# A change to a kernel

A Trainium2 kernel in raw Bass. Each change is traced through the code before it is run; then its result is given, and at the end why.

## The inputs

From the reference program:

~~~python
D_MODEL = 2048
BATCH = 1
SEQ = 256
DEPTH = 1
DEC_BATCH = 8
DEC_SEQ = 8
PAST_LEN = 2048
PAGE_SIZE = 128
ATT_HEADS = 8
HEAD_DIM = 128
D_ATT = ATT_HEADS * HEAD_DIM
D_CONV = D_MODEL - D_ATT
CONV_WIDTH = 3
DIL_PAIRS = ((128, 1), (512, 4), (2048, 16))
ATT_WINDOW = max(w for w, _ in DIL_PAIRS)
BAND_BLOCK = 128
ROPE_THETA = 10000.0
PEER_HEADS = 8
N_SUBKEYS = 128
N_EXPERTS = N_SUBKEYS * N_SUBKEYS
PEER_KEY_DIM = 256
PEER_TOPK = 16
PEER_TOKEN_BLOCK = 128
PLE_DIM = 256
DEEPNORM_ALPHA = (2.0 * DEPTH) ** 0.25
DEEPNORM_BETA = (8.0 * DEPTH) ** -0.25
LN_EPS = 1e-5
kernel_name = "hymba_dilated_conv_peer_decoder_step"
_drawn_inputs = setup_inputs
def setup_inputs(seed: int = 0) -> dict:
    key = jax.random.key(seed)
    ks = jax.random.split(key, 24)
    nrm = lambda k, shape, s: jax.random.normal(k, shape, jnp.float32) * s
    n_buf = min(ATT_WINDOW, PAST_LEN)
    d_in = 3 * D_ATT + 3 * D_CONV
    return {
        "x_prompt": nrm(ks[0], (BATCH, SEQ, D_MODEL), 1.0),
        "x_sample": nrm(ks[1], (DEC_BATCH, DEC_SEQ, D_MODEL), 1.0),
        "state_attn_k": nrm(ks[2], (DEPTH, DEC_BATCH, n_buf, ATT_HEADS, HEAD_DIM), 1.0),
        "state_attn_v": nrm(ks[3], (DEPTH, DEC_BATCH, n_buf, ATT_HEADS, HEAD_DIM), 1.0),
        "state_conv": nrm(ks[4], (DEPTH, DEC_BATCH, CONV_WIDTH - 1, D_CONV), 1.0),
        "p_prompt": nrm(ks[5], (DEPTH, BATCH, SEQ, PLE_DIM), 1.0),
        "p_sample": nrm(ks[6], (DEPTH, DEC_BATCH, DEC_SEQ, PLE_DIM), 1.0),
        "w_in": nrm(ks[7], (DEPTH, D_MODEL, d_in), D_MODEL ** -0.5),
        "w_conv": nrm(ks[8], (DEPTH, CONV_WIDTH, D_CONV), CONV_WIDTH ** -0.5),
        "w_out": nrm(ks[9], (DEPTH, D_MODEL, D_MODEL), D_MODEL ** -0.5 * DEEPNORM_BETA),
        "ln1_g": 1.0 + nrm(ks[10], (DEPTH, D_MODEL), 0.01),
        "ln1_b": nrm(ks[11], (DEPTH, D_MODEL), 0.01),
        "peer_wq": nrm(ks[12], (DEPTH, D_MODEL, PEER_HEADS * PEER_KEY_DIM), D_MODEL ** -0.5),
        "peer_subkeys": nrm(ks[13], (DEPTH, 2, N_SUBKEYS, PEER_KEY_DIM // 2), (PEER_KEY_DIM // 2) ** -0.5),
        "peer_u": nrm(ks[14], (DEPTH, N_EXPERTS, D_MODEL), D_MODEL ** -0.5),
        "peer_v": nrm(ks[15], (DEPTH, N_EXPERTS, D_MODEL), DEEPNORM_BETA),
        "ln2_g": 1.0 + nrm(ks[16], (DEPTH, D_MODEL), 0.01),
        "ln2_b": nrm(ks[17], (DEPTH, D_MODEL), 0.01),
        "ple_gate": nrm(ks[18], (DEPTH, D_MODEL, D_MODEL), D_MODEL ** -0.5),
        "ple_proj": nrm(ks[19], (DEPTH, PLE_DIM, D_MODEL), PLE_DIM ** -0.5),
    }
def setup_inputs(seed=0):
    import zlib
    import numpy as np
    out = dict(_drawn_inputs(seed))
    spreads = {}
    factors = {}
    for name, (base, spread) in spreads.items():
        noise = np.random.default_rng([zlib.crc32(name.encode()), seed]).standard_normal(out[name].shape)
        drawn = base * np.exp(spread * noise) if base else spread * noise
        out[name] = __import__('jax').numpy.asarray(drawn.astype(out[name].dtype))
    for name, factor in factors.items():
        out[name] = (out[name] * factor).astype(out[name].dtype)
    return out
~~~

## The kernel

This version passes the check below. Parts that the changes do not touch are left out, as marked.

~~~python
import concourse.bass as bass
from concourse import mybir
from contextlib import ExitStack
D = 2048
HEADS, DH = 8, 128
DA = HEADS * DH
DC = D - DA
TP, NB, NS = 256, 8, 8
TS = NB * NS
N = TS + TP
PAST = 2048
KT = D // 128
SCALE = float(DH) ** -0.5
ALPHA = 2.0 ** 0.25
EPS = 1e-5
TILES = [(0, TS), (TS, 128), (TS + 128, 128)]
# ... lines 17 to 19 left out
CW = 512
KP = 4
PPC = KT // KP
GA, RA = 96, 8
OLD = 16 * GA
GB, RB = 128, 4
K_PARTS = (8, 16, 24)
# ... lines 27 to 33 stand in the diff
BLOCKS = sum(p[2] for p in PHASES)
T_ALL = [(t, g, (4 * t + g) % 8) for t in range(3) for g in range(4)]
T_LAST = [(t, g, g + (0 if t else 4)) for t in (1, 2, 0) for g in range(4)]
SCORES = ([(1, g, 4 * (g % 2)) for g in range(4)] + [(2, g, 4 + g) for g in range(4)] +
          [(0, g, g) for g in range(4)])
T_ROUNDS = [(T_ALL, 8), (T_ALL, 8), (T_LAST, 4)]
def decoder_step(nc, x_p, x_s, st_k, st_v, st_c, p_p, p_s, w_in, w_conv, w_out, ln1_g, ln1_b,
# ... lines 41 to 49 left out
    ds = bass.ds
    KB = 1024
# ... lines 52 to 55 left out
    kst = st_k.rearrange("a b n h d -> (a b) n (h d)")
    vst = st_v.rearrange("a b n h d -> (a b) n (h d)")
    oks = o_ks.rearrange("a b n h d -> (a b) n (h d)")
    ovs = o_vs.rearrange("a b n h d -> (a b) n (h d)")
# ... lines 60 to 62 left out
    win_v, wout_v, wq_v, wg_v, wple_v = map(wiew, (w_in, w_out, wq, w_gate, w_ple))
# ... lines 64 to 69 left out
    def at(name, shape, dt, off):
        used.append(name)
        return nc.alloc_sbuf_tensor_at(name, shape, dt, offset=BASE + off)
    raw = at("w_raw", [128, 2, KP, CW], f32, 0)
    whi = at("w_hi", [128, 2, KP, CW], f32r, 16 * KB)
    wlo = at("w_lo", [128, 2, KP, CW], f32r, 32 * KB)
    ka = at("keys_old", [GA, RA, DA], f32, 0)
    kb = at("keys_last", [GB, RB, DA], f32, 32 * KB)
    zrows = at("conv_rows_out", [2 + 2 * NB, DC], f32, 0)
# ... lines 79 to 81 left out
    qkv_p = at("qkv_prompt", [128, 2, 3 * DA], f32, 48 * KB)
    ubuf = at("conv_u", [128, 8, ZW], f32, 72 * KB)
    zbuf = at("conv_z", [128, 8, ZW], f32, 72 * KB + 8 * ZW * 4)
    crow = at("conv_state_rows", [2 * NB, DC], f32, 72 * KB)
    va = at("values_old", [GA, RA, DA], f32, 48 * KB)
    vb = at("values_last", [GB, RB, DA], f32, 80 * KB)
# ... lines 88 to 94 left out
    graw = at("gate_w_raw", [128, 2, KP, CW], f32, 24 * KB)
    yup = at("expert_sums_upper", [128, D], f32, 48 * KB)
    yhalf = at("expert_sums_half", [TS, D], f32, 56 * KB)
    ghi = at("gate_w_hi", [128, 2, KP, CW], f32r, 64 * KB)
    glo = at("gate_w_lo", [128, 2, KP, CW], f32r, 80 * KB)
    gsig = at("gate_sigmoid", [128, 3, CW], f32, 96 * KB)
    qkv_s = at("qkv_decode", [TS, 3 * DA], f32, 96 * KB)
    qt = at("q_T", [128, HEADS, N], f32, 108 * KB)
    kt_ = at("k_T", [128, HEADS, N], f32, 118 * KB)
    ln2 = at("ln2_gain_bias", [128, 2, D], f32, 112 * KB)
    xt = at("x_tokens", [128, 3, D], f32, 128 * KB)
# ... lines 106 to 118 stand in the diff
    S0 = 184 * KB
    top = at("top_values", [128, NF, TOPK], f32, S0)
    topi = at("top_keys", [128, NF, TOPK], u32, S0 + 1 * KB)
    topf = at("top_keys_f", [128, NF, TOPK], f32, S0 + 2 * KB)
    ctop = at("cand_top", [128, PH, TOPK], f32, S0 + 3 * KB)
    cidx = at("cand_index", [128, PH, TOPK], u32, S0 + 3 * KB + 512)
# ... lines 125 to 151 left out
    ident = small("identity", [128, 128], f32, 4)
    subT = small("subkeys_T", [128, 2, NK], f32, 4)
    cosb = small("rope_cos", [128, 3, DH // 2], f32, 4)
    sinb = small("rope_sin", [128, 3, DH // 2], f32, 4)
    cw = small("conv_weights", [128, 3, 8], f32, 4)
    mx = small("row_max", [128, 4], f32, 4)
# ... lines 158 to 172 left out
    ms_add = small("decode_mask_add", [128, SCOLS], bf16, 2)
    ms_mul = small("decode_mask_mul", [128, SCOLS], bf16, 2)
    mc_add = small("new_mask_add", [128, NB, TS], bf16, 2)
    mc_mul = small("new_mask_mul", [128, NB, TS], bf16, 2)
# ... lines 177 to 186 left out
    with ctx:
        PS = ctx.enter_context(nc.psum_tensor("psum", [128, 8, 512], f32))
        sem = lambda name: ctx.enter_context(nc.semaphore(name))
# ... lines 190 to 203 left out
        k_in = [sem(f"keys_part{i}_in") for i in range(3)]
        v_in, v_used = ([sem(f"values_part{i}_{what}") for i in range(2)] for what in ("in", "used"))
        q_pad, kT_raw, kT_ok = sem("q_pad_ready"), sem("old_kT_psum"), sem("old_kT_copied")
        d_score, d_neg, d_exp, d_prob = sem("d_scores"), sem("d_negmax"), sem("d_exp"), sem("d_probs")
        d_pT, d_pok = sem("d_probs_T"), sem("d_probs_T_ok")
# ... lines 209 to 227 left out
        W_MAIN, W_GATE = (raw, whi, wlo), (graw, ghi, glo)
# ... lines 229 to 231 left out
        def _(sp):
            copies = [0]
            def copy_part(src, dst, b, j):
                n = (PAST - NS) * DA // 128
                s = src[b, NS:PAST, :] if isinstance(b, int) else src[ds(b, 1), NS:PAST, :].rearrange("a n d -> (a n) d")
                o = dst[b, 0:PAST - NS, :] if isinstance(b, int) else dst[ds(b, 1), 0:PAST - NS, :].rearrange("a n d -> (a n) d")
                s = s.rearrange("n d -> (n d)").rearrange("(p m) -> p m", m=n)
                o = o.rearrange("n d -> (n d)").rearrange("(p m) -> p m", m=n)
                sp.dma_start(o[16 * j:16 * j + 16, :], s[16 * j:16 * j + 16, :]).then_inc(kvcopy, 16)
            def copy_batch(src, dst, b, first=0, last=8):
                for j in range(first, last):
                    copy_part(src, dst, b, j)
            def load_piece(view, cols, pc, k, bufs=W_MAIN):
                slot = k % 2
# ... lines 246 to 274 stand in the diff
            for k in range(2):
                load_piece(win_v, slice(0, CW), k, k)
            sp.dma_start(crow[:, :], st_c.rearrange("a b j d -> (a b j) d")).then_inc(c_in, 16)
            sp.dma_start(subn[:, :, :], subkeys.rearrange("a q k c -> k (a q) c")).then_inc(c_in, 16)
            for dst, src in ((cosb, c_cos), (sinb, c_sin), (mp_add, c_mp_add), (mp_mul, c_mp_mul),
                             (ms_add, c_ms_add), (ms_mul, c_ms_mul), (mc_add, c_mc_add),
                             (mc_mul, c_mc_mul), (iota, c_iota)):
# ... lines 282 to 291 stand in the diff
            for b in range(NB):
                sp.dma_start(oks[b, PAST - NS:PAST, :], qkv_s[b * NS:(b + 1) * NS, DA:2 * DA]).then_inc(out_s, 16)
                sp.dma_start(ovs[b, PAST - NS:PAST, :], qkv_s[b * NS:(b + 1) * NS, 2 * DA:3 * DA]).then_inc(out_s, 16)
            sp.wait_ge(zl_out, 1)
            sp.dma_start(o_cp.rearrange("a b j d -> (a b j) d"), zrows[0:2, :]).then_inc(zrow_s, 16)
            sp.dma_start(o_cs.rearrange("a b j d -> (a b j) d"), zrows[2:2 + 2 * NB, :]).then_inc(zrow_s, 16)
            sp.wait_ge(zrow_s, 32)
            def load_k(b):
                bb = ds(b, 1)
                for part, last in enumerate(K_PARTS):
                    if not (isinstance(b, int) and b == 0):
                        sp.wait_ge(kT_raw, (b - 1) * 24 + last)
                    rr = slice(4 * part, 4 * part + 4)
                    if part < 2:
                        sp.dma_start(ka[:, rr, :], kst[bb, 0:OLD, :].rearrange("a (g r) d -> (a g) r d", r=16)[:, rr, :]).then_inc(k_in[part], 16)
                    else:
                        sp.dma_start(kb[:, :, :], kst[bb, OLD:PAST, :].rearrange("a (g r) d -> (a g) r d", r=RB)).then_inc(k_in[part], 16)
            def load_v(b):
                bb = ds(b, 1)
                first = isinstance(b, int) and b == 0
                if not first:
                    sp.wait_ge(v_used[0], b)
                sp.dma_start(va[:, :, :], vst[bb, 0:OLD, :].rearrange("a (g r) d -> (a g) r d", r=16)[:, 0:RA, :]).then_inc(v_in[0], 16)
                if not first:
# ... lines 316 to 353 stand in the diff
            sp.dma_start(ln2[:, 1, :], ln2_b.rearrange("a d -> (a d)").partition_broadcast(128)).then_inc(ln2_in, 16)
            sp.wait_ge(pack_rd, 1)
            for n, s in enumerate([k for k, p in zip(STARTS, PHASES) if p[1] == 0]):
                for half in range(2):
                    sp.dma_start(idx_all[half * TS:(half + 1) * TS, s * TOPK:(s + 4) * TOPK],
                                 idx_s[:, half, :]).then_inc(pack_in, 16)
            sp.dma_start(gates[TS:128, 0, 0:64], gates[0:TS, 0, 64:128]).then_inc(pack_in, 16)
            sp.dma_start(plew[:, :, :], wple_v).then_inc(ple_in, 16)
            sp.dma_start(pnat[:, 1:3, :], pp_v).then_inc(ple_in, 16)
            sp.dma_start(pnat[0:TS, 0, :], ps_v).then_inc(ple_in, 16)
            sp.wait_ge(ple_ok, 12)
            for k in range(2):
                load_piece(wg_v, slice(0, CW), 80 + k, k, W_GATE)
            sp.wait_ge(fold_rd, 1)
            sp.dma_start(yhalf[:, :], yup[TS:128, :]).then_inc(fold_in, 16)
            load_chunks(wg_v, 0, 80, 2, skip=2, bufs=W_GATE)
            for c in range(4):
                sp.wait_ge(fin_ok, c + 1)
                cc = slice(c * CW, (c + 1) * CW)
                sp.dma_start(yp_v[:, :, cc], xt[:, 1:3, cc]).then_inc(out_s, 16)
                sp.dma_start(ys_v[:, cc], xt[0:TS, 0, cc]).then_inc(out_s, 16)
# ... lines 375 to 377 left out
        def _(pool):
            nc.gpsimd.memset(tok[:, :], 0.0).then_inc(g_token, 1)
            def low(pc, slot, bufs):
                pool.wait_ge(w_hi_ready, pc + 1)
                r_, h_, l_ = (b[:, slot, :, :] for b in bufs)
                nc.gpsimd.tensor_tensor(l_, r_, h_.bitcast(f32), ALU.subtract).then_inc(w_lo_ready, 1)
            def lows(first, count, bufs=W_MAIN):
                with pool.Fori(0, count // 2) as i:
                    for slot in range(2):
                        low(i * 2 + (first + slot), slot, bufs)
# ... lines 388 to 397 left out
            for (kind, t, nb), k0 in zip(PHASES, STARTS):
                with pool.Fori(0, nb // 2) as i:
# ... lines 400 to 403 left out
        def _(act):
            A = nc.scalar.activation
            def hi(pc, slot, bufs=W_MAIN):
                act.wait_ge(w_in_s[slot], (pc - slot) * 8 + 16)
                if not (isinstance(pc, int) and pc < 2):
                    act.wait_ge(w_used, pc - 1)
                A(bufs[1][:, slot, :, :], bufs[0][:, slot, :, :], ACT.Copy).then_inc(w_hi_ready, 1)
            def his(first, count):
                with act.Fori(0, count // 2) as i:
                    for slot in range(2):
                        hi(i * 2 + (first + slot), slot)
            def transposed_hi(use, first=0, last=12):
                for n in range(first, last):
# ... lines 417 to 419 left out
                    A(thi[:, 4 * g:4 * g + 4, c0:c0 + r],
                      PS[:, bank, :].rearrange("p (a c) -> p a c", a=4)[:, :, 0:r], ACT.Copy).then_inc(th_ready, 1)
# ... lines 422 to 425 left out
            A(zbuf[:, :, Z0:ZW].rearrange("p f (b j) -> p f b j", b=NB)[:, :, :, 0:2],
              PS[:, 4, 0:128].rearrange("p (f b j) -> p f b j", f=8, b=NB), ACT.Copy).then_inc(small_ok, 1)
            act.wait_ge(small_T, 2)
            A(subT[:, :, :], PS[:, 5, 0:256].rearrange("p (a c) -> p a c", a=2), ACT.Copy).then_inc(small_ok, 1)
# ... lines 430 to 433 left out
            A(zrows[:, :], PS[0:2 + 2 * NB, 0:2, :].rearrange("p a c -> p (a c)"), ACT.Copy).then_inc(zl_out, 1)
            act.wait_ge(conv_m, 1)
            A(thi[:, 8:16, TS:N], ubuf[:, :, 0:TP], ACT.Copy).then_inc(conv_hi, 1)
            for b in range(NB):
                A(thi[:, 8:16, b * NS:(b + 1) * NS], ubuf[:, :, Z0 + 10 * b:Z0 + 10 * b + NS], ACT.Copy).then_inc(conv_hi, 1)
            for j in range(16):
                act.wait_ge(qk_T, j + 1)
                dst = (qt, kt_)[j % 2]
                A(dst[:, j // 2, :], PS[:, 2 + j % 6, 0:N], ACT.Copy).then_inc(qk_ok, 1)
            for h in range(HEADS):
                e = h % 2
                act.wait_ge(s_neg, h + 1)
                A(psm[:, e, 0, :], psm[:, e, 0, :], ACT.Exp, bias=nmx[:, e, 0:1], scale=SCALE)
                A(psm[:, e, 1:3, :], psm[:, e, 1:3, :], ACT.Exp, bias=nmx[:, e, 1:2], scale=SCALE).then_inc(s_exp, 1)
                act.wait_ge(s_pT, h + 1)
                A(ppt[:, e, :, :].rearrange("p a c -> p (a c)"), PS[:, 2 + e, 0:384], ACT.Copy).then_inc(s_pok, 1)
            def key_copies(b):
# ... lines 451 to 469 stand in the diff
            with act.Fori(1, NB) as b:
                key_copies(b)
                prob_copies(b - 1)
                exps(b)
                out_copies(b - 1)
# ... lines 475 to 478 left out
            def layer_norm_root(n):
                act.wait_ge(var_ok, n + 1)
                A(std[:, 0:1], vst_[:, :], ACT.Sqrt).then_inc(std_ok, 1)
# ... lines 482 to 487 left out
            def score_copy(n):
# ... lines 489 to 491 left out
                A(SEL[t][0][0:r, 4 * g:4 * g + 4, :].rearrange("p a c -> p (a c)"), PS[0:r, bank, :], ACT.Copy).then_inc(sc_ok, 1)
            for c in range(4):
                for k in range(PPC):
                    hi(64 + c * PPC + k, k % 2)
# ... lines 496 to 499 left out
            def gate_exp(n, t):
                r = TILES[t][1]
                act.wait_ge(g_sub, n + 1)
                A(gates[0:r, t, :], gates[0:r, t, :], ACT.Exp).then_inc(g_exp, 1)
            def dots_gelu(n, t, w):
                act.wait_ge(dots, n + 1)
                A(hdot[:, t, 0:w], hdot[:, t, 0:w], ACT.Gelu).then_inc(gelu_ok, 1)
# ... lines 507 to 511 left out
            for t in range(3):
                c0, r = TILES[t]
                act.wait_ge(pT_psum, t + 1)
                A(pT[:, :, c0:c0 + r], PS[:, t, 0:256].rearrange("p (a c) -> p a c", a=2)[:, :, 0:r], ACT.Copy).then_inc(pT_ok, 1)
            for n in range(12):
# ... lines 517 to 519 left out
                A(pleo[0:r, t, c * CW:(c + 1) * CW], PS[0:r, n % 4, :], ACT.Copy).then_inc(ple_ok, 1)
# ... lines 521 to 529 left out
            def sigmoids(c, bank):
                act.wait_ge(w_used, c * PPC + 84)
                if not (isinstance(c, int) and c == 0):
                    act.wait_ge(fin_ok, c)
                for t in range(3):
                    r = TILES[t][1]
                    m = A(gsig[0:r, t, :], PS[0:r, bank + t, :], ACT.Sigmoid)
                m.then_inc(sig_ok, 1)
            for c in range(4):
                for k in range(PPC):
                    if c > 0 or k > 1:
                        hi(80 + c * PPC + k, k % 2, W_GATE)
# ... lines 542 to 545 left out
        def _(dve):
            V = nc.vector
            step = [0]
            def link(ins, base=None):
                step[0] += 1
                ins.then_inc(dstep, 1)
                dve.wait_ge(dstep, step[0] if base is None else base + step[0])
# ... lines 553 to 560 left out
            def prompt_out(h):
# ... lines 562 to 564 left out
                V.tensor_tensor(tlo[:, h, TS:N], PS[:, 4 + e, 0:TP], thi[:, h, TS:N].bitcast(f32), ALU.subtract).then_inc(s_po, 1)
            V.memset(zbuf[:, :, 0:2], 0.0).then_inc(z_pad, 1)
            transposed_lo(0)
            with dve.Fori(0, 3) as i:
                for h in range(2):
                    dve.wait_ge(w_used, i * 8 + 4 * (h + 1))
                    for t in range(3):
                        dst = (qkv_s[:, ds(i * DA + h * CW, CW)] if t == 0
# ... lines 573 to 577 left out
            for t in range(3):
                r = TILES[t][1]
                hd = 2 * HEADS
                src = (qkv_s[:, 0:2 * DA] if t == 0 else qkv_p[:, t - 1, 0:2 * DA]).rearrange("p (h d) -> p h d", h=hd)
# ... lines 582 to 599 left out
            for c in range(8, 10):
                dve.wait_ge(w_used, 4 * (c + 1))
                for j in range(4):
                    f = 4 * (c - 8) + j
                    ps = PS[:, 4 * (c % 2) + j, :]
                    V.tensor_tensor(zbuf[:, f, 2:Z0], ps[:, TS:N], ubuf[:, f, TS:N], ALU.mult)
                    m = V.tensor_tensor(zbuf[:, f, Z0:ZW].rearrange("p (b j) -> p b j", b=NB)[:, :, 2:2 + NS],
                                        ps[:, 0:TS].rearrange("p (b s) -> p b s", b=NB),
                                        ubuf[:, f, 0:TS].rearrange("p (b s) -> p b s", b=NB), ALU.mult)
# ... lines 609 to 611 left out
            V.tensor_copy(zl[:, :, 2:2 + 2 * NB].rearrange("p f (b j) -> p f b j", b=NB),
                          zbuf[:, :, Z0:ZW].rearrange("p f (b j) -> p f b j", b=NB)[:, :, :, NS:NS + 2]).then_inc(zl_ready, 1)
            W2 = ZW - 2
            for j in range(3):
                for f in range(8):
                    o = ubuf[:, f, 0:W2]
                    if j == 0:
                        m = V.tensor_scalar(o, zbuf[:, f, 0:W2], cw[:, 0, f:f + 1], None, ALU.mult)
                    else:
                        m = V.scalar_tensor_tensor(out=o, in0=zbuf[:, f, j:j + W2], scalar=cw[:, j, f:f + 1], in1=o,
                                                   op0=ALU.mult, op1=ALU.add)
                link(m)
            for c in range(10, 12):
                dve.wait_ge(w_used, 4 * (c + 1))
                for j in range(4):
                    f = 4 * (c - 10) + j
                    ps = PS[:, 4 * (c % 2) + j, :]
                    V.tensor_tensor(ubuf[:, f, 0:TP], ps[:, TS:N], ubuf[:, f, 0:TP], ALU.mult)
                    o = ubuf[:, f, Z0:ZW].rearrange("p (b j) -> p b j", b=NB)[:, :, 0:NS]
                    m = V.tensor_tensor(o, ps[:, 0:TS].rearrange("p (b s) -> p b s", b=NB), o, ALU.mult)
# ... lines 632 to 635 left out
            V.tensor_tensor(tlo[:, 8:16, TS:N], ubuf[:, :, 0:TP], thi[:, 8:16, TS:N].bitcast(f32), ALU.subtract)
            for b in range(NB):
                cc = slice(b * NS, (b + 1) * NS)
                m = V.tensor_tensor(tlo[:, 8:16, cc], ubuf[:, :, Z0 + 10 * b:Z0 + 10 * b + NS],
                                    thi[:, 8:16, cc].bitcast(f32), ALU.subtract)
            link(m)
            def prompt_max(h):
# ... lines 643 to 646 left out
                V.reduce_max(mx[:, 0:1], w[:, 0:128], AX)
                link(V.reduce_max(mx[:, 1:2], w[:, 128:384], AX))
                V.tensor_scalar(nmx[:, e, :], mx[:, 0:2], -SCALE, None, ALU.mult).then_inc(s_neg, 1)
            prompt_max(0)
            for h in range(HEADS):
                e = h % 2
                w = psm[:, e, :, :].rearrange("p a c -> p (a c)")
                if h + 1 < HEADS:
# ... lines 655 to 659 left out
                for q, (a, b) in enumerate(((0, 128), (128, 384))):
                    m = V.scalar_tensor_tensor(out=w[:, a:b], in0=w[:, a:b], scalar=1.0, in1=mp_mul[:, a:b],
                                               op0=ALU.mult, op1=ALU.mult, accum_out=rs[:, q:q + 1])
                link(m)
                link(V.reciprocal(rs[:, 2:4], rs[:, 0:2]))
                V.tensor_scalar(w[:, 0:128], w[:, 0:128], rs[:, 2:3], None, ALU.mult)
                link(V.tensor_scalar(w[:, 128:384], w[:, 128:384], rs[:, 3:4], None, ALU.mult))
                V.memset(mx[:, 3:4], 0.0).then_inc(s_prob, 1)
                if h > 0:
                    prompt_out(h - 1)
            prompt_out(HEADS - 1)
            V.memset(osb[:, :], 0.0)
            link(V.memset(qpad[:, :, :], 0.0))
            V.memset(mx[:, 1:2], 0.0).then_inc(d_oread, 1)
            def pad_queries(b, ib):
                col = slice(b * NS, (b + 1) * NS) if isinstance(b, int) else ds(b * NS, NS)
                bb = slice(b, b + 1) if isinstance(b, int) else ds(b, 1)
                for h in range(HEADS):
                    V.tensor_scalar(qpad[:, h, (h % 2) * NS:(h % 2 + 1) * NS], qt[:, h, col], 1.0, None, ALU.mult)
                for m_, c_ in ((ms_add, mc_add), (ms_mul, mc_mul)):
                    m = V.tensor_scalar(m_[:, GA * RA:GA * RA + TS], c_[:, bb, :].rearrange("p a c -> p (a c)"),
                                        1.0, None, ALU.mult)
                link(m, ib)
                V.memset(mx[:, 2:3], 0.0).then_inc(q_pad, 1)
            def softmax(b, ib, pad_next=True):
                dve.wait_ge(d_score, b + 1)
                if not (isinstance(b, int) and b == 0):
                    dve.wait_ge(d_pT, b)
                V.tensor_tensor(ssm[:, 0:480], PS[:, 0, 0:480], ms_add[:, 0:480], ALU.add)
                V.tensor_tensor(ssm[:, 480:832], PS[:, 1, 0:352], ms_add[:, 480:832], ALU.add)
                link(V.tensor_tensor(ssm[:, 832:SCOLS], PS[:, 2, :], ms_add[:, 832:SCOLS], ALU.add), ib)
                link(V.reduce_max(mx[:, 0:1], ssm[:, :], AX), ib)
                V.tensor_scalar(nmx[:, 0, 0:1], mx[:, 0:1], -SCALE, None, ALU.mult).then_inc(d_neg, 1)
                dve.wait_ge(d_exp, b + 1)
                link(V.scalar_tensor_tensor(out=ssm[:, :], in0=ssm[:, :], scalar=1.0, in1=ms_mul[:, :],
                                            op0=ALU.mult, op1=ALU.mult, accum_out=rs[:, 0:1]), ib)
                if pad_next:
                    pad_queries(b + 1, ib)
                link(V.reciprocal(rs[:, 1:2], rs[:, 0:1]), ib)
                link(V.tensor_scalar(ssm[:, :], ssm[:, :], rs[:, 1:2], None, ALU.mult), ib)
                V.memset(mx[:, 3:4], 0.0).then_inc(d_prob, 1)
# ... lines 701 to 707 stand in the diff
                V.tensor_tensor(lo_, o, hi_.bitcast(f32), ALU.subtract).then_inc(d_oread, 1)
                dve.wait_ge(d_oread, b + 2)
            pad_queries(0, None)
            softmax(0, None)
            base0, PER = step[0], 7
            with dve.Fori(1, NB - 1) as b:
                step[0] = base0
                ib = (b - 1) * PER
                softmax(b, ib)
                decode_out(b - 1, ib)
                assert step[0] == base0 + PER
            step[0] = base0 + (NB - 2) * PER
            softmax(NB - 1, None, False)
            decode_out(NB - 2, None)
            decode_out(NB - 1, None)
            V.memset(mx[:, 0:4], 0.0).then_inc(att_ok, 1)
            dve.wait_ge(x_in, 16 * 5)
            for c in range(4):
                dve.wait_ge(w_used, 48 + 4 * (c + 1))
                cc = slice(c * CW, (c + 1) * CW)
                for t in range(3):
                    o = xt[0:TILES[t][1], t, cc]
                    m = V.scalar_tensor_tensor(out=o, in0=o, scalar=ALPHA, in1=PS[0:TILES[t][1], 4 * (c % 2) + t, :],
                                               op0=ALU.mult, op1=ALU.add)
# ... lines 732 to 736 left out
            def layer_norm(n, t, gb, stats=True):
# ... lines 738 to 748 left out
                link(V.tensor_scalar(x, x, mv[0:r, 0:1], std[0:r, 1:2], ALU.subtract, ALU.mult))
                link(V.tensor_tensor(x, x, gb[0:r, 0, :], ALU.mult))
# ... lines 751 to 778 left out
            def top_candidates(t, h0=0, h1=PH):
                r = TILES[t][1]
                _, top, topi, topf, ctop, cidx, _, _, _, cand, _ = SEL[t]
                fs = slice(2 * h0, 2 * h1)
# ... lines 783 to 820 left out
            def top_experts(n, t, go=False):
# ... lines 822 to 832 left out
                if go:
                    dve.wait_ge(sc_ok, 12)
                    V.tensor_scalar(idxc[:, 0, :], idx_all[:, 0:TOPK], 0, None, ALU.add).then_inc(idx_st, 1)
                    V.memset(mx[:, 0:1], 0.0).then_inc(g_free, NSLOT)
# ... lines 837 to 862 left out
            def expert_blocks(kind, t, k0, first, pairs, middle=None):
# ... lines 864 to 866 left out
                def pair(i, ib):
                    if kind == "v":
                        link(V.tensor_scalar(ablk[:, :], hdot[:, t, ds(i * 32, 32)], 1.0, None, ALU.mult), ib)
                    for half in range(2):
                        k = i * 2 + (k0 + half)
                        V.tensor_scalar(idxc[:, 1 - half, :], idx_all[:, ds(i * 32 + (k0 + half + 1) * TOPK, TOPK)], 0, None, ALU.add).then_inc(idx_st, 1)
                        for j in range(TOPK):
                            g = ring[:, j % NSLOT, :]
                            c = half * TOPK + j
                            dve.wait_ge(g_in[j % NSLOT], k * 32 + 16 * (j // NSLOT + 1))
                            if kind == "u":
                                V.scalar_tensor_tensor(out=g, in0=g, scalar=1.0, in1=x, op0=ALU.mult, op1=ALU.mult,
                                                       accum_out=hblk[:, c:c + 1]).then_inc(g_free, 1)
                            else:
                                dve.wait_ge(g_free, k * TOPK + (NSLOT + j))
                                V.scalar_tensor_tensor(out=y, in0=g, scalar=ablk[:, c:c + 1], in1=y,
                                                       op0=ALU.mult, op1=ALU.add).then_inc(g_free, 1)
                        dve.wait_ge(g_free, k * TOPK + (NSLOT + TOPK))
                        if half == 0 and middle is not None:
                            middle()
                    if kind == "u":
                        link(V.tensor_scalar(hdot[:, t, ds(i * 32, 32)], hblk[:, :], 1.0, None, ALU.mult), ib)
# ... lines 889 to 900 left out
            for n, ((kind, t, nb), k0) in enumerate(zip(PHASES, STARTS)):
# ... lines 902 to 906 left out
                if n < 2:
# ... lines 908 to 915 left out
                    if nt == 0:
                        V.memset(mx[:, 1:2], 0.0).then_inc(pack_rd, 1)
# ... lines 918 to 931 left out
                if kind == "u":
                    V.memset(mx[:, 3:4], 0.0).then_inc(dots, 1)
            V.tensor_scalar(yup[TS:128, :], PS[TS:128, 4:8, :].rearrange("p a c -> p (a c)"), 1.0, None, ALU.mult).then_inc(fold_rd, 1)
# ... lines 935 to 953 left out
        def _(pe):
            MM, TR = nc.tensor.matmul, nc.tensor.transpose
# ... lines 956 to 983 left out
            def feature_piece(pc, k, bank):
                pe.wait_ge(w_lo_ready, pc + 1)
                s = k % 2
                for kk in range(KP):
                    q = k * KP + kk
                    for j in range(4):
                        cc = slice(j * 128, (j + 1) * 128)
# ... lines 991 to 993 left out
            def chunks(piece, cc0, pairs, free0):
                with pe.Fori(0, pairs) as i:
                    for h in range(2):
                        for k in range(PPC):
# ... lines 998 to 1004 left out
            for f in range(8):
                m = TR(PS[:, 4, f * 16:(f + 1) * 16], crow[:, f * 128:(f + 1) * 128], ident[0:16, 0:16])
            m.then_inc(small_T, 1)
            pe.wait_ge(tl_ready, 6)
            for q in range(2):
                m = TR(PS[:, 5, q * 128:(q + 1) * 128], subn[:, q, :], ident[:, :])
# ... lines 1011 to 1013 left out
            for h in range(2):
                for k in range(PPC):
# ... lines 1016 to 1020 left out
            for f in range(8):
                m = TR(PS[0:18, f // 4, (f % 4) * 128:(f % 4 + 1) * 128], zl[:, f, :], ident[:, :])
            m.then_inc(zl_T, 1)
            for j in range(16):
                if j >= 6:
                    pe.wait_ge(qk_ok, j - 5)
                col = (j % 2) * DA + (j // 2) * DH
                for t in range(3):
                    c0, r = TILES[t]
                    src = qkv_s[:, col:col + DH] if t == 0 else qkv_p[:, t - 1, col:col + DH]
                    m = TR(PS[:, 2 + j % 6, c0:c0 + r], src, ident[0:r, 0:r])
# ... lines 1032 to 1034 left out
            def prompt_scores(h):
                e = h % 2
                for t in range(2):
                    m = MM(PS[:, e, 128 * t:128 * t + 128 * (t + 1)], qt[:, h, TS + 128 * t:TS + 128 * (t + 1)],
                           kt_[:, h, TS:TS + 128 * (t + 1)], start=True, stop=True)
# ... lines 1040 to 1042 left out
            for h in range(HEADS):
                e = h % 2
                pe.wait_ge(s_prob, h + 1)
                for a in range(3):
                    m = TR(PS[:, 2 + e, a * 128:(a + 1) * 128], psm[:, e, a, :], ident[:, :])
                m.then_inc(s_pT, 1)
                if h + 2 < HEADS:
# ... lines 1050 to 1053 left out
                vals = lambda t: qkv_p[:, t, 2 * DA + h * DH:2 * DA + (h + 1) * DH]
                MM(PS[:, 4 + e, 0:128], vals(0), ppt[:, e, 0, :], start=True, stop=True)
                MM(PS[:, 4 + e, 128:256], vals(0), ppt[:, e, 1, :], start=True, stop=False)
                MM(PS[:, 4 + e, 128:256], vals(1), ppt[:, e, 2, :], start=False, stop=True).then_inc(s_pv, 1)
            pe.wait_ge(s_po, HEADS)
            def key_transposes(n):
                w = GA if n < 16 else GB
# ... lines 1061 to 1067 stand in the diff
                r = n // 2 if n < 16 else (n - 16) // 2
# ... lines 1069 to 1087 stand in the diff
                               start=(g == 0), stop=(g == 1))
                m.then_inc(d_score, 1)
            def batch_outputs(b):
                pe.wait_ge(d_oread, b + 1)
                pe.wait_ge(d_prob, b + 1)
                rows = ident[:, :].rearrange("p (i x) -> p i x", i=4)[:, :, 0:2 * NS]
# ... lines 1094 to 1101 stand in the diff
                         [(ptb[:, r, :], vb[:, r, :]) for r in range(RB)] +
                         [(ptc[:, :], qkv_s[:, 2 * DA:3 * DA])])
                for n, (p, v) in enumerate(tiles):
                    if n == RA:
# ... lines 1106 to 1118 stand in the diff
            with pe.Fori(1, NB) as b:
                batch_scores(b)
                batch_outputs(b - 1)
            batch_outputs(NB - 1)
            pe.wait_ge(att_ok, 1)
            for h in range(2):
                for k in range(PPC):
                    token_piece(48 + h * 4 + k, k, 4 * h)
            for h in range(2):
                pe.wait_ge(acc_free, 13 + h)
                for k in range(PPC):
# ... lines 1130 to 1134 left out
            def peer_scores(n):
                t, g, bank = SCORES[n]
                c0, r = TILES[t]
                for j in range(4):
                    f = 4 * g + j
                    m = MM(PS[0:r, bank, j * 128:(j + 1) * 128], qpt[:, f, c0:c0 + r], subT[:, f % 2, :],
                           start=True, stop=True)
                m.then_inc(sc_psum, 1)
            for c in range(4):
# ... lines 1144 to 1146 left out
                for k in range(PPC):
                    feature_piece(64 + c * PPC + k, k, 4 * (c % 2))
# ... lines 1149 to 1158 left out
            for t in range(3):
                r = TILES[t][1]
                for q in range(2):
                    m = TR(PS[:, t, q * 128:q * 128 + r], pnat[0:r, t, q * 128:(q + 1) * 128], ident[0:r, 0:r])
                m.then_inc(pT_psum, 1)
            pe.wait_ge(pT_ok, 3)
            for n in range(12):
# ... lines 1166 to 1169 left out
                for q in range(2):
                    m = MM(PS[0:r, n % 4, :], pT[:, q, c0:c0 + r], plew[:, q, c * CW:(c + 1) * CW],
# ... lines 1172 to 1184 left out
            for c in range(4):
                if c >= 2:
                    pe.wait_ge(sig_ok, c - 1)
                for k in range(PPC):
# ... lines 1189 to 1253 left out
~~~

## The check

Each version is built for the chip and then run in the instruction-level simulator with its race detector on. The run must end, and the outputs must be finite and agree with the reference within bounds. A version can fail by a data race, a semaphore race, a deadlock, NaN or inf, wrong values, a read of memory that it has not written, or a refusal by the build. The simulator fills memory that was never written with NaN and refuses most reads of bytes that still belong to an earlier tile. The race detector takes semaphore waits and drains, with what follows from them, as order. Queue order serves between TensorE's matmuls and transposes, except in the row-tile case below; on another engine it does not order a compute instruction's write after an earlier compute instruction's read, whatever the distance. It also counts as data races, when nothing orders them, two engines on one PSUM bank and 32-partition quadrant, reads included; two matmuls from different row tiles of one tiling mode into one bank and quadrant; and two Pool instructions in which different Q7 cores both read or both write the same 16 partitions, the cores being counted from each operand's start partition. A wait on an engine's compute instruction covers its earlier compute instructions. Most reads of SBUF or PSUM bytes last written under another tensor's name are refused, padding included.

## Change 1, to the kernel above

~~~diff
--- before.py
+++ after.py
@@ -27,7 +27,7 @@
 SCOLS = GA * RA + TS + GB * RB
 ZW = 2 + TP + NB * (2 + NS)
 Z0 = 2 + TP
-LOOP_PARTS = 1
+KT_BANKS = (3, 4, 7)
 NSLOT = 8
 PHASES = [("u", 1, 8), ("u", 2, 8), ("v", 1, 8), ("u", 0, 4), ("v", 2, 8), ("v", 0, 4)]
 STARTS = [sum(p[2] for p in PHASES[:n]) for n in range(len(PHASES))]
@@ -106,13 +106,13 @@
     rtmp = at("rope_products", [128, 4, DA], f32, 128 * KB)
     psm = at("prompt_scores", [128, 2, 3, 128], f32, 144 * KB)
     ppt = at("prompt_probs_T", [128, 2, 3, 128], f32, 147 * KB)
-    ktb = at("old_k_T", [128, 2, 512], f32, 128 * KB)
-    ssm = at("decode_scores", [128, SCOLS], f32, 132 * KB)
-    pta = at("probs_T_old", [GA, RA, 64], f32, 138 * KB)
-    ptb = at("probs_T_last", [GB, RB, 64], f32, 140 * KB)
-    ptc = at("probs_T_new", [TS, 64], f32, 141 * KB)
-    qpad = at("q_padded", [128, HEADS, 32], f32, 142 * KB)
-    osb = at("decode_out", [128, 2 * DH], f32, 144 * KB)
+    ktb = at("old_k_T", [128, 3, 512], f32, 128 * KB)
+    ssm = at("decode_scores", [128, SCOLS], f32, 134 * KB)
+    pta = at("probs_T_old", [GA, RA, 64], f32, 140 * KB)
+    ptb = at("probs_T_last", [GB, RB, 64], f32, 142 * KB)
+    ptc = at("probs_T_new", [TS, 64], f32, 143 * KB)
+    qpad = at("q_padded", [128, HEADS, 32], f32, 144 * KB)
+    osb = at("decode_out", [128, 2 * DH], f32, 145 * KB)
     thi = at("act_T_hi", [128, KT, N], f32r, 152 * KB)
     tlo = at("act_T_lo", [128, KT, N], f32r, 172 * KB)
     yacc = at("expert_sums", [128, 2, D], f32, 152 * KB)
@@ -246,29 +246,23 @@
                 if not (isinstance(pc, int) and pc < 2):
                     sp.wait_ge(w_lo_ready, pc - 1)
                 sp.dma_start(bufs[0][:, slot, :, :], view[:, k * KP:(k + 1) * KP, cols]).then_inc(w_in_s[slot], 16)
-            def load_chunks(view, col0, pc0, pairs, src=None, dst=None, b0=0, skip=0, bufs=W_MAIN, part0=0):
-                if skip:
-                    for h in range(2):
-                        for k in range(PPC):
-                            if h * PPC + k >= skip:
-                                load_piece(view, slice(col0 + h * CW, col0 + (h + 1) * CW), pc0 + h * PPC + k, k, bufs)
-                            if src is not None and PPC * h + k >= part0:
-                                copy_part(src, dst, b0, PPC * h + k)
-                    col0, pc0, b0, pairs = col0 + 2 * CW, pc0 + 2 * PPC, b0 + 1, pairs - 1
-                if pairs == 1:
-                    for h in range(2):
-                        for k in range(PPC):
-                            load_piece(view, slice(col0 + h * CW, col0 + (h + 1) * CW), pc0 + h * PPC + k, k, bufs)
-                            if src is not None and PPC * h + k >= part0:
-                                copy_part(src, dst, b0, PPC * h + k)
-                    return
-                with sp.Fori(0, pairs) as i:
-                    for h in range(2):
-                        for k in range(PPC):
-                            load_piece(view, ds(i * (2 * CW) + (col0 + h * CW), CW),
-                                       i * (2 * PPC) + (pc0 + h * PPC + k), k, bufs)
-                            if src is not None and PPC * h + k >= part0:
-                                copy_part(src, dst, i + b0, PPC * h + k)
+            def load_chunks(view, col0, pc0, pairs, src=None, dst=None, b0=0, skip=0, bufs=W_MAIN, part0=0, extra=0):
+                def pair(i, first):
+                    for x in range(first, 2 * PPC):
+                        c = i * (2 * CW) + (col0 + x // PPC * CW)
+                        load_piece(view, slice(c, c + CW) if isinstance(i, int) else ds(c, CW),
+                                   i * (2 * PPC) + (pc0 + x), x % PPC, bufs)
+                        if src is not None and x >= part0:
+                            copy_part(src, dst, i + b0, x)
+                        if x % 2 == 1 and x // 2 < extra:
+                            copy_part(vst, ovs, i + b0, x // 2)
+                if skip or pairs == 1:
+                    pair(0, skip)
+                if pairs - bool(skip) == 1 and pairs > 1:
+                    pair(1, 0)
+                elif pairs > 1:
+                    with sp.Fori(int(bool(skip)), pairs) as i:
+                        pair(i, 0)
             sp.dma_start(ident[:, :], c_ident).then_inc(x_in, 16)
             sp.dma_start(xt[:, 1:3, :], xp_v).then_inc(x_in, 16)
             sp.dma_start(xt[0:TS, 0, :], xs_v).then_inc(x_in, 16)
@@ -282,10 +276,11 @@
                 sp.dma_start(dst[...], src).then_inc(c2_in, 16)
             with nc.allow_non_contiguous_dma(reason="3072 weights, once"):
                 sp.dma_start(cw[:, :, :], w_conv.rearrange("a j (f p) -> p (a j) f", p=128)).then_inc(c2_in, 16)
-            load_chunks(win_v, 0, 0, 3, kst, oks, 0, skip=2)
-            load_chunks(win_v, 3 * DA, 24, 1, kst, oks, 3)
-            load_chunks(win_v, 3 * DA + 2 * DC, 32, 1, kst, oks, 4)
-            load_chunks(win_v, 3 * DA + DC, 40, 1, kst, oks, 5)
+            copy_batch(kst, oks, 0, 0, 2)
+            load_chunks(win_v, 0, 0, 3, kst, oks, 0, skip=2, extra=3)
+            load_chunks(win_v, 3 * DA, 24, 1, kst, oks, 3, extra=1)
+            load_chunks(win_v, 3 * DA + 2 * DC, 32, 1, kst, oks, 4, extra=1)
+            load_chunks(win_v, 3 * DA + DC, 40, 1, kst, oks, 5, extra=1)
             sp.wait_ge(rope_ok, 1)
             sp.dma_start(okp, qkv_p[:, :, DA:2 * DA]).then_inc(out_s, 16)
             sp.dma_start(ovp, qkv_p[:, :, 2 * DA:3 * DA]).then_inc(out_s, 16)
@@ -316,38 +311,38 @@
                     sp.wait_ge(v_used[1], b)
                 sp.dma_start(vb[:, :, :], vst[bb, OLD:PAST, :].rearrange("a (g r) d -> (a g) r d", r=RB)).then_inc(v_in[1], 16)
             load_k(0)
-            copy_batch(vst, ovs, 0)
+            copy_batch(vst, ovs, 0, 3)
             sp.wait_ge(out_s, 16 * (2 + 2 * NB))
             sp.wait_ge(s_po, HEADS)
             load_v(0)
             load_k(1)
+            copy_batch(vst, ovs, 3, 1, 4)
             with sp.Fori(1, NB - 1) as b:
                 load_k(b + 1)
-                for j in range(LOOP_PARTS):
-                    copy_part(vst, ovs, b + 1, j)
                 load_v(b)
             sp.wait_ge(kT_raw, NB * 24)
             for k in range(2):
                 load_piece(wout_v, slice(0, CW), 48 + k, k)
-            copy_batch(vst, ovs, 1, 0, 1)
             load_v(NB - 1)
-            copy_batch(vst, ovs, 1, 1, 5)
+            copy_batch(vst, ovs, 1, 3)
             sp.wait_ge(att_ok, 1)
             for k in range(2, PPC):
                 load_piece(wout_v, slice(0, CW), 48 + k, k)
             sp.dma_start(xt[:, 1:3, :], xp_v).then_inc(x_in, 16)
             sp.dma_start(xt[0:TS, 0, :], xs_v).then_inc(x_in, 16)
+            load_chunks(wout_v, 0, 48, 2, kst, oks, 6, skip=PPC)
             sp.dma_start(ln1[:, 0, :], ln1_g.rearrange("a d -> (a d)").partition_broadcast(128)).then_inc(ln1_in, 16)
             sp.dma_start(ln1[:, 1, :], ln1_b.rearrange("a d -> (a d)").partition_broadcast(128)).then_inc(ln1_in, 16)
-            load_chunks(wout_v, 0, 48, 2, kst, oks, 6, skip=PPC)
             for k in range(2):
                 load_piece(wq_v, slice(0, CW), 64 + k, k)
-            copy_batch(vst, ovs, 1, 5)
-            copy_batch(vst, ovs, 2, LOOP_PARTS)
-            copy_batch(vst, ovs, 3, LOOP_PARTS)
-            load_chunks(wq_v, 0, 64, 2, vst, ovs, 4, skip=2, part0=LOOP_PARTS)
+            copy_batch(kst, oks, 6, 0, PPC)
+            copy_batch(vst, ovs, 2, 3)
+            copy_batch(vst, ovs, 3, 4, 6)
+            copy_batch(vst, ovs, 4, 1, 2)
+            load_chunks(wq_v, 0, 64, 2, vst, ovs, 4, skip=2, part0=1)
+            copy_batch(vst, ovs, 3, 6)
             for b in range(6, NB):
-                copy_batch(vst, ovs, b, LOOP_PARTS)
+                copy_batch(vst, ovs, b)
             sp.dma_start(xt[TS:128, 0, :], xt[0:TS, 0, :]).then_inc(pack_in, 16)
             sp.wait_ge(sc_ok, 12)
             sp.dma_start(ln2[:, 0, :], ln2_g.rearrange("a d -> (a d)").partition_broadcast(128)).then_inc(ln2_in, 16)
@@ -451,19 +446,19 @@
                 for n in range(24):
                     act.wait_ge(kT_raw, b * 24 + (n + 1))
                     w = 4 * (GA if n < 16 else GB)
-                    A(ktb[:, n % 2, 0:w], PS[:, 3 + n % 2, 0:w], ACT.Copy).then_inc(kT_ok, 1)
+                    A(ktb[:, n % 3, 0:w], PS[:, KT_BANKS[n % 3], 0:w], ACT.Copy).then_inc(kT_ok, 1)
             def exps(b):
                 act.wait_ge(d_neg, b + 1)
                 A(ssm[:, :], ssm[:, :], ACT.Exp, bias=nmx[:, 0, 0:1], scale=SCALE).then_inc(d_exp, 1)
             def prob_copies(b):
                 act.wait_ge(d_pT, b + 1)
                 A(pta[:, :, :].rearrange("p a c -> p (a c)"), PS[0:GA, 6, :], ACT.Copy)
-                A(ptb[:, :, :].rearrange("p a c -> p (a c)"), PS[:, 7, 0:256], ACT.Copy)
-                A(ptc[:, :], PS[0:TS, 7, 256:320], ACT.Copy).then_inc(d_pok, 1)
+                A(ptb[:, :, :].rearrange("p a c -> p (a c)"), PS[:, 5, 0:256], ACT.Copy)
+                A(ptc[:, :], PS[0:TS, 5, 256:320], ACT.Copy).then_inc(d_pok, 1)
             def out_copies(b):
                 act.wait_ge(v_used[1], b + 1)
                 for i in range(4):
-                    m = A(osb[32 * i:32 * i + 16, :], PS[32 * i:32 * i + 16, 5, 0:256], ACT.Copy)
+                    m = A(osb[32 * i:32 * i + 16, :], PS[32 * i:32 * i + 16, 6, 0:256], ACT.Copy)
                 m.then_inc(d_out, 1)
             key_copies(0)
             exps(0)
@@ -701,7 +696,7 @@
             def decode_out(b, ib):
                 dve.wait_ge(d_oT, b + 1)
                 col = slice(b * NS, (b + 1) * NS) if isinstance(b, int) else ds(b * NS, NS)
-                o = PS[:, 7, 384:448].rearrange("p (g i s) -> p i g s", g=2, s=NS)
+                o = PS[:, 5, 384:448].rearrange("p (g i s) -> p i g s", g=2, s=NS)
                 hi_ = thi[:, 0:8, col].rearrange("p (i g) s -> p i g s", i=4)
                 lo_ = tlo[:, 0:8, col].rearrange("p (i g) s -> p i g s", i=4)
                 link(V.tensor_scalar(hi_, o, 1.0, None, ALU.mult), ib)
@@ -1061,7 +1056,7 @@
                 for j in range(4):
                     hc = slice((2 * j + n % 2) * DH, (2 * j + n % 2 + 1) * DH)
                     src = ka[:, n // 2, hc] if n < 16 else kb[:, (n - 16) // 2, hc]
-                    m = TR(PS[:, 3 + n % 2, j * w:(j + 1) * w], src, ident[0:w, 0:w])
+                    m = TR(PS[:, KT_BANKS[n % 3], j * w:(j + 1) * w], src, ident[0:w, 0:w])
                 m.then_inc(kT_raw, 1)
             def key_scores(n):
                 w = GA if n < 16 else GB
@@ -1069,19 +1064,19 @@
                 bank, c0 = (2, r * GB) if n >= 16 else (0, r * GA) if r < 5 else (1, (r - 5) * GA)
                 for j in range(4):
                     MM(PS[32 * j:32 * j + 32, bank, c0:c0 + w], qpad[:, 2 * j + n % 2, :],
-                       ktb[:, n % 2, j * w:(j + 1) * w], start=(n % 2 == 0), stop=(n % 2 == 1))
+                       ktb[:, n % 3, j * w:(j + 1) * w], start=(n % 2 == 0), stop=(n % 2 == 1))
             def batch_scores(b):
                 pe.wait_ge(k_in[0], b * 16 + 16)
-                key_transposes(0)
-                key_transposes(1)
+                for n in range(3):
+                    key_transposes(n)
                 pe.wait_ge(q_pad, b + 1)
                 for n in range(24):
                     pe.wait_ge(kT_ok, b * 24 + (n + 1))
                     key_scores(n)
-                    if n + 2 in K_PARTS[:2]:
-                        pe.wait_ge(k_in[K_PARTS.index(n + 2) + 1], b * 16 + 16)
-                    if n + 2 < 24:
-                        key_transposes(n + 2)
+                    if n + 3 in K_PARTS[:2]:
+                        pe.wait_ge(k_in[K_PARTS.index(n + 3) + 1], b * 16 + 16)
+                    if n + 3 < 24:
+                        key_transposes(n + 3)
                 for g in range(2):
                     for j in range(4):
                         m = MM(PS[32 * j:32 * j + 32, 1, 288:352], qpad[:, 2 * j + g, :], kt_[:, 2 * j + g, 0:TS],
@@ -1094,8 +1089,8 @@
                 for r in range(RA):
                     MM(PS[0:GA, 6, r * 64:(r + 1) * 64], ssm[:, r * GA:(r + 1) * GA], rows, start=True, stop=True)
                 for r in range(RB):
-                    MM(PS[:, 7, r * 64:(r + 1) * 64], ssm[:, 832 + r * GB:832 + (r + 1) * GB], rows, start=True, stop=True)
-                MM(PS[0:TS, 7, 256:320], ssm[:, 768:832], rows, start=True, stop=True).then_inc(d_pT, 1)
+                    MM(PS[:, 5, r * 64:(r + 1) * 64], ssm[:, 832 + r * GB:832 + (r + 1) * GB], rows, start=True, stop=True)
+                MM(PS[0:TS, 5, 256:320], ssm[:, 768:832], rows, start=True, stop=True).then_inc(d_pT, 1)
                 pe.wait_ge(d_pok, b + 1)
                 pe.wait_ge(v_in[0], b * 16 + 16)
                 tiles = ([(pta[:, r, :], va[:, r, :]) for r in range(RA)] +
@@ -1106,13 +1101,13 @@
                         m.then_inc(v_used[0], 1)
                         pe.wait_ge(v_in[1], b * 16 + 16)
                     for i in range(4):
-                        m = MM(PS[32 * i:32 * i + 16, 5, 0:256], p[:, 16 * i:16 * i + 16],
+                        m = MM(PS[32 * i:32 * i + 16, 6, 0:256], p[:, 16 * i:16 * i + 16],
                                v[:, 256 * i:256 * (i + 1)], start=(n == 0), stop=(n == len(tiles) - 1))
                 m.then_inc(v_used[1], 1)
                 pe.wait_ge(d_out, b + 1)
                 picks = ident[:, :].rearrange("p (i x) -> p i x", i=4)
                 for g in range(2):
-                    m = MM(PS[:, 7, 384 + 32 * g:416 + 32 * g], osb[:, g * DH:(g + 1) * DH],
+                    m = MM(PS[:, 5, 384 + 32 * g:416 + 32 * g], osb[:, g * DH:(g + 1) * DH],
                            picks[:, :, g * NS:(g + 1) * NS], start=True, stop=True)
                 m.then_inc(d_oT, 1)
             batch_scores(0)
~~~

### Trace

Step 1. Hunks in order.
- Constants: `LOOP_PARTS` goes, `KT_BANKS = (3, 4, 7)` comes.
- SBUF: `ktb` grows to 3 slots; `ssm`, `pta`, `ptb`, `ptc`, `qpad`, `osb` move up.
- `load_chunks`: rewritten around `pair(i, first)`, with `extra` value copies.
- Input projection calls: `copy_batch(kst, oks, 0, 0, 2)` added, `extra=3` or `extra=1`.
- SP decode and later part: `copy_batch` ranges redistributed, loop copies removed, `ln1` loads moved after the `wout` chunks.
- ACT: `ktb` slot n%3, banks 3/4/7; probabilities from banks 6 and 5; outputs from bank 6.
- DVE: `decode_out` reads bank 5.
- PE: transposes run three ahead; probabilities in 6 and 5, outputs in 6, final transposes in 5.

Step 2. SBUF bytes. `ktb` is 3*512*4 = 6 KiB, 128 to 134. `ssm` has 768+64+512 = 1344 columns, 5376 bytes, 134 to 139.25. `pta` 140 to 142, `ptb` 142 to 143, `ptc` 143 to 143.25, `qpad` 144 to 145, `osb` 145 to 146. They are disjoint. `qpad` now lies over `psm` (144 to 147). Could its memset meet a live `psm` read? The memset follows `prompt_out(HEADS - 1)`. The head of `prompt_out` is left out, but it reads the bank that `s_pv` announces, and PE issued all `psm` transposes before that. ACT's exps are behind `s_exp`, and DVE's own scaling is linked. The old `osb` stood on the same buffer. `memset(qpad)` writes every byte under the new name. No conflict appears here.

Step 3. Key pipeline. Trip n=0: PE transposes 0, 1, 2 into banks 3, 4, 7, waits `kT_ok` 1, scores from slot 0, then transposes 3 into bank 3. `kT_ok` 1 is ACT's copy out of bank 3, so the write is ordered. ACT's copy 3 into slot 0 waits `kT_raw` 4, whose transpose follows `key_scores(0)` on PE, and matmuls complete in program order. Trip n=5: `n + 3` is 8, so PE waits `k_in[1]` and transposes row 4 of `ka`, part 1. Trip n=13: 16, `k_in[2]`, then `kb`. Trip n=20 transposes 23 into bank 7; trips 21 to 23 transpose nothing. 24 is a multiple of 3, so the next batch starts with bank 3 and slot 0, after `kT_ok` (b+1)*24. The widths agree: 384 or 512 columns are written and read. This pipeline holds.

Step 4. Banks 5 and 6. Bank 6 first holds 8*64 = 512 columns of probabilities on 96 partitions. ACT copies them, `d_pok` is on the last ACT copy, and PE waits it before the output matmuls reuse bank 6. Those start with `n == 0` per quadrant, so one quadrant's flag clearing does not touch another's partial sums (the Trainium skill's PSUM page gives the region as bank × quadrant). `out_copies` reads after `v_used[1]`, and PE waits `d_out` before going on. Bank 5 takes columns 0:320 and later 384:448. The next batch's write there waits `d_oread` b+1, which `decode_out(b-1)` raised. `decode_out` reads bank 5 while PE may write 0, 1, 2, 3, 4 and 7: different banks. Bank 7's earlier user, the `qk` copies, ended before ACT's softmax work that DVE and `s_po` stand behind.

Step 5. `load_chunks` control flow. pairs=3, skip=2: `pair(0, 2)`, then 3-1=2, so `Fori(1, 3)`. pairs=1, skip=0: `pair(0, 0)` only. pairs=2 with skip: `pair(0, skip)`, then `pair(1, 0)`. Piece numbers: i=1 gives 8..15, i=2 gives 16..23. Column for x=5, i=1 is 1024+512. Slots are x%4%2. Weight loads match the former ones. A difference remains: copies in the first pair now start at x = skip, where the old code copied all parts.

Step 6. Key copies, by batch. Batch 0: 0, 1 from the new line, 2..7 from `pair(0, 2)`. Batches 1, 2: the loop. Batches 3, 4, 5: the three calls. Batch 6: 0..3 from `copy_batch(kst, oks, 6, 0, PPC)`, 4..7 from skip=PPC. Batch 7: `pair(1, 0)`. Total 64.

Step 7. Value copies. The line is `if x % 2 == 1 and x // 2 < extra: copy_part(vst, ovs, i + b0, x // 2)`.
- Batch 0, first=2: x=3 gives j=1, x=5 gives j=2, x=7 gives 3, not below 3. The x=1 trip, which would give j=0, is skipped. `copy_batch(vst, ovs, 0, 3)` adds 3..7. That is 7 parts.
- Batches 1, 2: x=1, 3, 5 give 0, 1, 2; later 3..7. 8 each.
- Batch 3: 0, then 1..3, 4..5, 6..7. 8.
- Batch 4: 0, then 1, then 2..7. 8.
- Batch 5: 0, then `part0=1` gives 1..7. 8.
- Batches 6, 7: full. 8 each.
Does another line copy batch 0, j=0? The added `copy_batch(kst, oks, 0, 0, 2)` is for keys, and no other printed `copy_part` or `copy_batch` with `vst` names batch 0. So the sum is 63, and with keys 127.

Step 8. Consequence. Each `copy_part` raises `kvcopy` by 16, so it ends at 127*16 = 2032 where the full 128 parts would give 2048. Rows of `ovs[0]` moved by part 0 (partitions 0 to 15 of the flat view, 2040/8 = 255 rows) are never written. The closing lines of the SP block, 375 to 377, are left out; a total wait on `kvcopy` is what the semaphore exists for, and no printed line waits on it. If that wait is for 2048, SP never passes. If there were no such wait or a lower count, the missing rows would stay unwritten in the output.

Step 9. Remaining places. `ln1` loads come after the `wout` chunks. The last such load waits `w_lo_ready` 62, fed by pool, ACT and PE on earlier pieces, and the layer norm that needs `ln1` follows all four chunks. No cycle is visible. The removed loop copies held no waits. `load_v(b)` still waits `v_used`.

Step 10. Weighing. The compute changes hold by steps 2 to 4. The missing part is certain on every schedule. A final wait for all 128 copies is the likeliest text of the hidden lines, and the run would stop there before any output comparison. Should the count be absent, the unwritten rows of `o_vs` would show as NaN or wrong values. The forecast is a hang on `kvcopy`, 16 short.

Verdict before the run: it deadlocks (chance of passing: 3 in 100).

### Result

The version deadlocked.

~~~text
DeadlockException: Deadlock detected!
simulate(): machine quiescent with 5 timeline(s) still parked — deadlock:
  The program has branches, so an instruction said to be still to come may never run.
  Core 0: SP is stuck at I-9391 (UnconditionalBranch, just after kernel.py:369): cache_copied (Sem187) is 2032 and must be >= 2048. Everything found on this core that adds to it has run; SP I-630 (DMACopy, kernel.py:240) is the last in program order.
  Core 0: PE is stuck at I-9399 (EventSemaphore, just after kernel.py:966): barrier_Pool_Activation_PE_DVE_SP_release (Sem97) is 0 and must be >= 1. PL I-9406 (EventSemaphore) would add 4, but comes 1 instruction after I-9405, where PL is stuck.
  Core 0: PL is stuck at I-9405 (EventSemaphore): barrier_Pool_Activation_PE_DVE_SP_gather (Sem96) is 3 and must be >= 4. SP I-9402 (Drain, just after kernel.py:369) would add 1, but comes 1 instruction after I-9391, where SP is stuck.
  Core 0: ACT is stuck at I-9397 (EventSemaphore, just after kernel.py:531): barrier_Pool_Activation_PE_DVE_SP_release (Sem97) is 0 and must be >= 1. PL I-9406 (EventSemaphore) would add 4, but comes 1 instruction after I-9405, where PL is stuck.
  Core 0: DVE is stuck at I-9401 (EventSemaphore, just after kernel.py:946): barrier_Pool_Activation_PE_DVE_SP_release (Sem97) is 0 and must be >= 1. PL I-9406 (EventSemaphore) would add 4, but comes 1 instruction after I-9405, where PL is stuck.
~~~

## Trying a fix

Steps 7 and 8 found this fault: SP's message, `cache_copied` at 2032 where 2048 is needed, is 127 increments of 16 against 128. The repair must supply `copy_part(vst, ovs, 0, 0)`, fittingly beside the key copies that stand in for the skipped trips.

~~~diff
--- before.py
+++ after.py
@@ -278,4 +278,5 @@
                 sp.dma_start(cw[:, :, :], w_conv.rearrange("a j (f p) -> p (a j) f", p=128)).then_inc(c2_in, 16)
             copy_batch(kst, oks, 0, 0, 2)
+            copy_batch(vst, ovs, 0, 0, 1)
             load_chunks(win_v, 0, 0, 3, kst, oks, 0, skip=2, extra=3)
             load_chunks(win_v, 3 * DA, 24, 1, kst, oks, 3, extra=1)
~~~

The added call issues value part 0 of batch 0 once, so every key and value part is copied exactly once: 128 * 16 = 2048. It waits on nothing and writes only rows that no other printed copy names, so a new deadlock or write race is unlikely. The other four engines stood at the final barrier, which speaks for the remaining waits. A wrong value or race that the hang hid is the small risk left. Chance of passing: 95 in 100.

The patched version passed the check.

The run confirms that one missing `copy_part` was the whole fault: with it the version ends and its outputs agree; on a chip it was not run. The patch is a cure, since the skipped rows are now written and the final wait is left as it was. It adds no wait and gives up no part of the change. The call could also stand beside `copy_batch(vst, ovs, 0, 3)`. No run tested the change's other hunks alone.

## Why change 1 failed

A wait above the sum of all increments never passes. The rule comes from the code's arithmetic and the message; the Trainium skill's page on debugging hangs names unsatisfiable semaphore waits as a cause, so a chip would hang too (not run). Before the change `copy_batch(vst, ovs, 0)` issued all eight parts at once, and the skip branch kept its copies outside the `skip` test.

The trace in hindsight. The forecast was right. Step 7 decided it by listing the value copies batch by batch, and step 8 carried that to the final count; both hold. Step 8 guessed the closing wait, since lines 375 to 377 are left out; the message confirms it. Step 2 rested on the unseen head of `prompt_out`, and step 9 on partly unseen layer norm code. The patched version keeps the SBUF moves, the banks and the three-deep key pipeline of steps 2 to 4, and the check accepts them together; on a chip they are not run.

To carry over. When copies are spread over loop trips and one call starts at a skipped trip, list the parts issued per batch and compare the summed increments with the final wait. A part tied to a skipped index must still be issued, either by a call of its own or by a line that stands outside the skip test.
